# A change to a kernel

A Trainium2 kernel in Tile. Each change is traced through the code before it is run; then its result is given, and at the end why.

## The inputs

From the reference program:

~~~python
D_MODEL = 2048
BATCH = 1
SEQ = 256
DEPTH = 2
N_A_LAYERS = DEPTH // 2
N_B_LAYERS = DEPTH - N_A_LAYERS
EPS = 1e-6
GLA_HEADS = 4
GLA_KEY_DIM = D_MODEL // 2
GLA_VAL_DIM = D_MODEL
GLA_HEAD_K = GLA_KEY_DIM // GLA_HEADS
GLA_HEAD_V = GLA_VAL_DIM // GLA_HEADS
GLA_GATE_RANK = 16
GLA_GATE_NORMALIZER = 16.0
GLA_CHUNK = 64
MOBA_HEADS = 16
MOBA_HEAD_DIM = D_MODEL // MOBA_HEADS
MOBA_BLOCK = 256
MOBA_TOPK = 3
MOBA_Q_CHUNK = 32
REL_BUCKETS = 32
REL_MAX_DISTANCE = 128
FFN_HIDDEN = ((8 * D_MODEL // 3 + 255) // 256) * 256
CONV_WIDTH = 3
kernel_name = "yoco_gla_moba_convffn_t5bias"
_drawn_inputs = setup_inputs
def setup_inputs(seed: int = 0) -> dict:
    key = jax.random.key(seed)
    ks = jax.random.split(key, 21)
    f32 = jnp.float32
    def nrm(k, shape, scale):
        return jax.random.normal(k, shape, f32) * scale
    def gain(k, shape):
        return 1.0 + 0.02 * jax.random.normal(k, shape, f32)
    D, KD, VD, R = D_MODEL, GLA_KEY_DIM, GLA_VAL_DIM, GLA_GATE_RANK
    HD = MOBA_HEADS * MOBA_HEAD_DIM
    F = FFN_HIDDEN
    return {
        "x": nrm(ks[0], (BATCH, SEQ, D), 1.0),
        "gla_norm": gain(ks[1], (N_A_LAYERS, D)),
        "gla_w_in": nrm(ks[2], (N_A_LAYERS, D, 2 * KD + 2 * VD), D ** -0.5),
        "gla_gk_w1": nrm(ks[3], (N_A_LAYERS, D, R), D ** -0.5),
        "gla_gk_w2": nrm(ks[4], (N_A_LAYERS, R, KD), R ** -0.5),
        "gla_gk_b": nrm(ks[5], (N_A_LAYERS, KD), 0.1),
        "gla_o_norm": gain(ks[6], (N_A_LAYERS, GLA_HEAD_V)),
        "gla_w_out": nrm(ks[7], (N_A_LAYERS, VD, D), VD ** -0.5),
        "kv_norm": gain(ks[8], (D,)),
        "kv_w": nrm(ks[9], (D, 2 * HD), D ** -0.5),
        "k_norm_w": gain(ks[10], (MOBA_HEAD_DIM,)),
        "moba_norm": gain(ks[11], (N_B_LAYERS, D)),
        "moba_w_q": nrm(ks[12], (N_B_LAYERS, D, HD), D ** -0.5),
        "moba_q_norm": gain(ks[13], (N_B_LAYERS, MOBA_HEAD_DIM)),
        "moba_w_out": nrm(ks[14], (N_B_LAYERS, HD, D), HD ** -0.5),
        "rel_bias": nrm(ks[15], (REL_BUCKETS, MOBA_HEADS), 0.2),
        "ffn_norm": gain(ks[16], (DEPTH, D)),
        "ffn_w_up": nrm(ks[17], (DEPTH, D, 2 * F), D ** -0.5),
        "ffn_conv_w": nrm(ks[18], (DEPTH, CONV_WIDTH, 2 * F), CONV_WIDTH ** -0.5),
        "ffn_conv_b": nrm(ks[19], (DEPTH, 2 * F), 0.02),
        "ffn_w_down": nrm(ks[20], (DEPTH, F, D), F ** -0.5),
    }
def setup_inputs(seed=0):
    import zlib
    import numpy as np
    out = dict(_drawn_inputs(seed))
    spreads = {}
    factors = {'gla_o_norm': 4.389,
     'kv_norm': 8.0,
     'k_norm_w': 8.0,
     'moba_norm': 8.0,
     'moba_q_norm': 8.0,
     'ffn_norm': 3.051,
     'ffn_conv_b': 3.02,
     'rel_bias': 3.101}
    for name, (base, spread) in spreads.items():
        noise = np.random.default_rng([zlib.crc32(name.encode()), seed]).standard_normal(out[name].shape)
        drawn = base * np.exp(spread * noise) if base else spread * noise
        out[name] = __import__('jax').numpy.asarray(drawn.astype(out[name].dtype))
    for name, factor in factors.items():
        out[name] = (out[name] * factor).astype(out[name].dtype)
    return out
~~~

## The kernel

This version passes the check below. Parts that the changes do not touch are left out, as marked.

~~~python
import math
from contextlib import ExitStack, nullcontext
import concourse.bass as bass
import concourse.tile as tile
from concourse import mybir
from concourse._compat import with_exitstack
F32 = mybir.dt.float32
F32R = mybir.dt.float32r
I32 = mybir.dt.int32
AF = mybir.ActivationFunctionType
OP = mybir.AluOpType
AX = mybir.AxisListType
PSUM = bass.MemoryType.PSUM
DRAM = bass.MemoryType.DRAM
D = 2048
S = 256
KT = D // 128
NP = KT // 2
KD = 1024
VD = 2048
GH = 4
HV = VD // GH
MH = 16
F = 5632
FT = F // 128
EPS = 1e-6
NEG = -3.0e38
C_GN, C_KVN, C_MN, C_FN, C_ON, C_KN, C_QN, C_CW = 0, 16, 32, 48, 80, 84, 85, 86
C_CB = C_CW + 2 * 3 * 2 * FT
NC_COLS = C_CB + 2 * 2 * FT
def _order(text):
    return [(int(k.rstrip("+^")), k[len(k.rstrip("+^")):]) for k in text.split()]
LAG = 8
UP_LAG = (8, 11)
EARLY = (1, 3)
ASIDE = (5, 7, 9, 11, 13, 15, 16)
MADE = {5: 0, 17: (1, 4), 7: 1, 9: 2, 11: 3, 19: (4, 4), 13: 5, 15: 6, 16: 7, 12: 9, 14: 11, 10: 8, 8: 10, 18: 6, 6: 4}
FIRST = "0 1+ 2 3+ 4 5+ 7+ 6 9+ 11+ 8 13+ 15+ 10 16+ 17+ 18 19+ 12+ 14+ 20 21"
ORDERS = [[_order(FIRST), _order("0 2 4 6 1+ 3+ 5+ 7+ 9+ 11+ 13+ 18 15^ 14+ 16+ 17^ 19+ 12^ 10+ 8^ 20 21")],
          [_order(FIRST), _order("0 1+ 3+ 5+ 2 7+ 9+ 11+ 4 13^ 15+ 16+ 17^ 6+ 18^ 19+ 12^ 14+ 10^ 8+ 20 21")]]
def _tail(order):
    return min(3, len(order) - 1 - max(i for i, (_, seven) in enumerate(order) if seven))
class WeightStream:
    AHEAD = 2
    def __init__(self, tc, raw, parts):
        self.tc, self.nc, self.raw, self.parts = tc, tc.nc, raw, parts
        self.halves = []
        self.tiles, self.split = {}, {}
        self.n_dma = self.n_split = 0
        self.cuts, self.lead = {}, {}
        self.loads, self.holds, self.row = [], {}, None
        self.slot, self.first, self.x_low = None, None, None
    def _half(self, src, deep, far, home=""):
        self.halves.append((src, deep, far, home))
    @staticmethod
    def rows(w, g, c0, n=2048):
        return w[g, 128 * c0:128 * (c0 + n)].rearrange("(p c) -> p c", p=128)
    def add(self, w, g, cols, deep):
        for c0 in range(0, cols, 2048):
            n = min(2048, cols - c0)
            rows = self.rows(w, g, c0, n)
            for o in range(0, n, 1024):
                self._half(rows[:, o:o + 1024], deep, 7)
    def add_quads(self, w, g, order, parked):
        for i, (_, seven) in enumerate(order):
            rows = self.rows(w, g, 2048 * i)
            if seven:
                self._half(rows[:, 512:1024], True, 10)
                self._half(rows[:, 1024:2048], True, 10)
                for o in (0, 1024):
                    self._half(parked[g, i][:, o:o + 1024], True, 10, seven)
            else:
                for o in (0, 1024):
                    self._half(rows[:, o:o + 1024], True, 10)
    def buffer(self, name="wraw"):
        return self.raw.tile([128, 1024], F32, name=name, tag="half")
    def start(self, engine, dst, src):
        n = len(self.loads)
        with self.tc.issue_after(self.row) if self.row and n < 32 else nullcontext():
            d = engine.dma_start(dst, src)
        self.loads.append(d.ins)
        if engine is self.nc.sync:
            self.row = d.ins
        if n in self.holds:
            self.behind(d, self.holds[n])
        return d
    def behind(self, d, n):
        self.tc.add_manual_dep(d.ins, self.loads[n].name,
                               mybir.DependencyInfo(mybir.DependencyClass.Sync, mybir.DependencyReason.DATA))
    def _dma(self, upto):
        while self.n_dma < min(upto, len(self.halves)):
            n = self.n_dma
            src, _, _, home = self.halves[n]
            width = src.shape[1]
            t = self.slot([128, 1024], F32, "sums") if home == "^" else self.buffer("ahead" if home else "wraw")
            for a, b in self.cuts.get(n, ((0, width),)):
                self.load = self.start(self.nc.sync, t[:, a:b], src[:, a:b])
                for job in self.lead.get((n, a), ()):
                    job()
            self.tiles[n] = t[:, :width]
            self.n_dma += 1
    def prefetch(self, i):
        nc = self.nc
        while self.n_split < len(self.halves):
            n = self.n_split
            _, deep, far, _ = self.halves[n]
            if n > i + self.AHEAD + deep:
                break
            self._dma(n + 1)
            src = self.tiles.pop(n)
            hi = self.parts.tile([128, 1024], F32R, name="whi")
            lo = self.parts.tile([128, 1024], F32R, name="wlo")
            for a, b in ((0, 512), (512, 1024)) if n < 4 else ((0, src.shape[1]),):
                with self.tc.issue_after(self.first) if n + a else nullcontext():
                    self.high = nc.scalar.copy(hi[:, a:b], src[:, a:b])
                with nullcontext() if n + a else self.tc.issue_after(self.x_low):
                    self.low = nc.vector.tensor_sub(lo[:, a:b], src[:, a:b], hi[:, a:b].bitcast(F32))
            self.split[n] = (hi, lo)
            self.n_split += 1
            self._dma(n + 1 + far)
    def get(self, i, less=0):
        self.prefetch(i - less)
        return self.split.pop(i)
@with_exitstack
def trunk(ctx: ExitStack, tc: tile.TileContext, xT, cst, msk, w1p, w2a, w_k, w_qa, w_v2, w_v, w_gt, w_got2, w_got,
          w_up02, w_up0, w_dn0, w_kk, w_kv, w_mq2, w_mq, w_mot, w_up12, w_up1, w_dn1, rel, out):
    nc = tc.nc
    V, A, T = nc.vector, nc.scalar, nc.tensor
    keep = ctx.enter_context(tc.tile_pool(name="keep", bufs=1))
    big = ctx.enter_context(tc.tile_pool(name="big", bufs=32))
    raw = ctx.enter_context(tc.tile_pool(name="raw", bufs=10))
    parts = ctx.enter_context(tc.tile_pool(name="parts", bufs=4))
    tmp = ctx.enter_context(tc.tile_pool(name="tmp", bufs=6))
    small = ctx.enter_context(tc.tile_pool(name="small", bufs=2))
    acc_ps = ctx.enter_context(tc.tile_pool(name="acc_ps", bufs=3, space=PSUM))
    mis_ps = ctx.enter_context(tc.tile_pool(name="mis_ps", bufs=2, space=PSUM))
    dram = ctx.enter_context(tc.tile_pool(name="dram", bufs=1, space=DRAM))
    def slot(shape, dt, name):
        return big.tile(shape, dt, name=name, tag="slot")
    def temp(name, shape=(128, 2, S), dt=F32):
        return tmp.tile(list(shape), dt, name=name, tag="temp")
    def bank(name, shape):
        return mis_ps.tile(list(shape), F32, name=name, tag="bank")
    ws = WeightStream(tc, raw, parts)
    ahead = [[(g, i) for g, order in enumerate(orders) for i, (_, seven) in enumerate(order) if seven]
             for orders in ORDERS]
    parked = []
    for layer, todo in enumerate(ahead):
        t = dram.tile([len(todo), 128, 2048], F32, name=f"tsum{layer}")
        parked.append({at: t[n] for n, at in enumerate(todo)})
    plan = [(w_v2, 1, 16384), (w_k, 2, 8192), (w_qa, 2, 8192), (w_v, 2, 8192), (w_gt, 4, 8192), (w_got2, 1, 16384), (w_got, 2, 8192),
            (w_up02, 1, 16384), (w_up0, FT // 2 - 2, 8192), (w_dn0, 2, None),
            (w_mq2, 1, 16384), (w_mq, 2, 8192), (w_kk, 4, 8192), (w_kv, 4, 8192), (w_mot, 4, 8192),
            (w_up12, 1, 16384), (w_up1, FT // 2 - 2, 8192), (w_dn1, 2, None)]
    for w, groups, cols in plan:
        for g in range(groups):
            if cols:
                ws.add(w, g, cols, False)
            else:
                layer = int(w is w_dn1)
                ws.add_quads(w, g, ORDERS[layer][g], parked[layer])
    ws.slot = slot
    hs = [slot([128, 2, 2, S], F32, f"h{p}") for p in range(NP // 2)]
    h = [hs[p // 2][:, p % 2] for p in range(NP)]
    cs = keep.tile([128, NC_COLS], F32, name="cs")
    mk = keep.tile([128, 256], F32, name="mk")
    ones = keep.tile([128, 128], F32R, name="ones")
    one = keep.tile([128, 1], F32, name="one")
    kqw = keep.tile([128, 1], F32, name="kqw")
    mhalf = keep.tile([128, 8], F32, name="mhalf")
# ... lines 171 to 174 left out
    for _ in range(10):
        T.matmul(junk, ones, idle, start=True, stop=True)
    V.memset(one, 1.0)
    gn = keep.tile([128, KT], F32, name="gn")
    V.memset(mhalf, -0.5)
    def load_x(p):
        for i in range(2) if p == 0 else (slice(0, 2),):
            ws.start(nc.sync if p else A, h[p][:, i], xT[p].rearrange("a (b c) -> a b c", b=2)[:, i])
    ws.cuts = {n: ((0, 512), (512, 1024)) for n in range(2)}
    for p, at in ((0, (0, 0)), (1, (1, 512)), (2, (3, 0)), (3, (5, 0)), (4, (7, 0)), (5, (9, 0)), (6, (11, 0)),
                  (7, (13, 0))):
        ws.lead.setdefault(at, []).append(lambda p=p: load_x(p))
    w1f = slot([128, KT, 16], F32, "w1f")
    w2s = slot([17, KD], F32, "w2s")
    def load_rest():
        ws.holds.update((len(ws.loads) + i, 12) for i in range(4))
        ws.start(nc.sync, w1f.rearrange("a b c -> a (b c)"), w1p)
        ws.start(nc.sync, w2s, w2a)
        ws.start(nc.sync, cs, cst)
        ws.start(nc.sync, mk, msk)
    ws.lead[15, 0] = [load_rest]
    ws.lead[0, 0].append(lambda: nc.sync.dma_start(gn, cst[:, C_GN:C_GN + KT]))
    ws._dma(6)
    A.preload_act_table_set("natural_log_exp_and_others")
    ident = mk[:, 0:128]
    tri = mk[:, 128:256].bitcast(I32)
    def col(c):
        return gn[:, c - C_GN:c - C_GN + 1] if C_GN <= c < C_GN + KT else cs[:, c:c + 1]
    def make_xw(p, c, name):
        x = slot([128, 2, 2 * S], F32R, name)
        for i in range(2):
            n = col(c + 2 * p + i)
            if ws.x_low:
                hi = A.activation(x[:, i, :S], h[p][:, i, :], AF.Copy, scale=n)
                ws.first = ws.first or hi.ins
            else:
                V.tensor_scalar(x[:, i, :S], h[p][:, i, :], n, None, op0=OP.mult)
            low = V.scalar_tensor_tensor(x[:, i, S:], h[p][:, i, :], n, x[:, i, :S].bitcast(F32),
                                         op0=OP.mult, op1=OP.subtract)
            ws.x_low = ws.x_low or low.ins
        return x
    def add_squares(p, acc):
        if p == 0:
            A.activation(acc, h[p], AF.Square)
        else:
            sq = temp("hsq")
            A.activation(sq, h[p], AF.Square)
            V.tensor_add(acc, acc, sq)
    def rsqrt(dst, src, scale, shape):
        m = temp("rs_m", shape)
        V.tensor_scalar(m, src, scale, EPS, op0=OP.mult, op1=OP.add)
        y = temp("rs_y", shape)
        A.activation(y, m, AF.Ln)
        A.activation(y, y, AF.Exp, scale=-0.5)
        u = temp("rs_u", shape)
        A.activation(u, y, AF.Square)
        V.tensor_mul(u, u, m)
        V.tensor_scalar(u, u, -0.5, 1.5, op0=OP.mult, op1=OP.add)
        V.tensor_mul(dst, y, u)
    def spread_sum(ps, sq):
        halves_ = temp("sum_parts", dt=F32R)
        split(halves_[:, 0], halves_[:, 1], sq)
        for i in range(2):
            T.matmul(ps, ones, halves_[:, i], start=i == 0, stop=i == 1)
    def token_rstd(acc, columns):
        ps = bank("sum_h", (128, S + 2))
        V.tensor_add(acc[:, 0], acc[:, 0], acc[:, 1])
        spread_sum(ps[:, :S], acc[:, 0])
        n = S + 2 if columns else S
        if columns:
            sum_columns(ps[:, S:], acc)
        r = small.tile([128, S + 2], F32, name="rstd_h")
        rsqrt(r[:, :n], ps[:, :n], 1.0 / D, (128, n))
        return r[:, :S], r[:, S:]
    def sum_columns(ps, acc):
        for t in range(2):
            T.matmul(ps[:, t:t + 1], acc[:, 0, 128 * t:128 * t + 128], one, start=True, stop=True)
    def column_rstd(acc):
        ps = bank("sum_h", (128, 2))
        V.tensor_add(acc[:, 0], acc[:, 0], acc[:, 1])
        sum_columns(ps, acc)
        m, r = (small.tile([128, 2], F32, name=n) for n in ("mean_h", "col_h"))
        V.tensor_scalar(m, ps, 1.0 / D, EPS, op0=OP.mult, op1=OP.add)
        nc.gpsimd.tensor_tensor(r, m, mhalf[:, :2], op=OP.pow)
        return r
    cur = [0]
    later = []
    def after(steps, job):
        later.append((cur[0] + steps, job))
    def make_ahead(layer, w, steps):
        def work(at):
            two = [ws.buffer("ahead") for _ in range(2)]
            b12, b11, b22, b21 = (t[:, o:o + 512] for t in two for o in (0, 512))
            jobs = [lambda: V.tensor_sub(b22, b22, b12), lambda: V.tensor_sub(b12, b12, b11),
                    lambda: V.tensor_add(b11, b22, b11), lambda: V.tensor_sub(b21, b21, b11)]
            src = ws.rows(w, at[0], 2048 * at[1])
            for t, o in zip(two, (0, 1024)):
                with tc.issue_after(ws.load.ins):
                    nc.sync.dma_start(t, src[:, o:o + 1024])
            def turn(job):
                with tc.issue_after(ws.low.ins):
                    job()
            def store():
                for t, o in zip(two, (0, 1024)):
                    nc.gpsimd.dma_start(parked[layer][at][:, o:o + 1024], t)
            for i, job in enumerate(jobs):
                after(5 + i, lambda job=job: turn(job))
            after(8, store)
        for i, at in zip(steps, ahead[layer], strict=True):
            after(i, lambda at=at: work(at))
    def after_high():
        return tc.issue_after(ws.high.ins)
    def after_low():
        return tc.issue_after(ws.low.ins)
    def step(less=0):
        due = [job for at, job in later if at <= cur[0]]
        later[:] = [(at, job) for at, job in later if at > cur[0]]
        for job in due:
            job()
        halves_ = ws.get(cur[0], less)
        cur[0] += 1
        return halves_
    def gemm_tok(xs, groups=1):
        out_ = [acc_ps.tile([128, 2, 512], F32, name="acc") for _ in range(groups)]
        for q0 in range(0, KT, 2):
            for ps in out_:
                hi, lo = step()
                for ks in ((0,), (1,)) if cur[0] < 5 and groups > 1 else ((0, 1),):
                    tiles_ = [(q0 + k, t, k * 512) for k in ks for t in range(2)]
                    for x0 in (0, S):
                        for kt, t, c in tiles_:
                            T.matmul(ps[:, t, :], xs(kt)[:, x0 + 128 * t:x0 + 128 * t + 128], hi[:, c:c + 512],
                                     start=kt == 0 and x0 == 0, stop=False)
                    for kt, t, c in tiles_:
                        T.matmul(ps[:, t, :], xs(kt)[:, 128 * t:128 * t + 128], lo[:, c:c + 512],
                                 start=False, stop=kt == KT - 1)
        ws.prefetch(cur[0])
        return out_ if groups > 1 else out_[0]
    def square(y, x, spread=False):
        def row(m, copy):
            xs_ = x[32 * m:32 * m + 32].rearrange("a t (n c b) -> a n t c b", c=4, b=32)
            for c in range(4):
                copy(y[32 * c:32 * c + 32, :, :, 32 * m:32 * m + 32], xs_[:, :, :, c])
        def row_behind(m):
            with after_high():
                row(m, A.copy)
        for m in range(4):
            if spread:
                after(2 + m, lambda m=m: row_behind(m))
            else:
                row(m, nc.gpsimd.tensor_copy)
    def squares(name, xs):
        x, y = slot([128, 2, 512], F32, name + "T"), slot([128, 4, S], F32, name)
        for t in range(2):
            with after_low():
                V.transpose(x[:, t], xs[t])
        square(y.rearrange("p n (t s) -> p n t s", t=2), x, True)
        return y
    def rows(xs):
        return lambda kt: xs[kt // 2][:, kt % 2, :]
    def bc(r):
        return r[:, None, :S].to_broadcast([128, 2, S])
    def split(dst_hi, dst_lo, src):
        A.copy(dst_hi, src)
        V.tensor_sub(dst_lo, src, dst_hi.bitcast(F32))
    class Norm:
        def __init__(self, c, name, rows=True, columns=False):
            self.c, self.name, self.rows, self.columns, self.xs = c, name, rows, columns, {}
            self.acc = keep.tile([128, 2, S], F32, name="acc_sq", tag="acc_sq")
        def operand(self, p):
            self.xs[p] = make_xw(p, self.c, self.name)
        def feed(self, p):
            self.operand(p)
            add_squares(p, self.acc)
        def close(self):
            if self.rows:
                self.rstd, self.col = token_rstd(self.acc, self.columns)
            else:
                self.col = column_rstd(self.acc)
    make_ahead(0, w_dn0, [24 + 9 * i for i in range(len(ahead[0]))])
    nrm = Norm(C_GN, "xw", columns=True)
    for p in range(2):
        nrm.operand(p)
    for p in range(2, NP):
        after(2 * p - 3, lambda p=p: nrm.operand(p))
    for p in range(NP):
        after(8 + p, lambda p=p: first_squares(p))
    after(17, nrm.close)
    def first_squares(p):
        with tc.issue_after(ws.high.ins):
            add_squares(p, nrm.acc)
    xs = rows(nrm.xs)
    vg0 = [slot([128, 2, 512], F32R, f"vg0{hd}") for hd in range(GH)]
    vg1 = [slot([128, 2, 512], F32, f"vg1{i}") for i in range(2)]
    vg = [(vg0[hd], vg1[hd // 2][:, hd % 2, :]) for hd in range(GH)]
    def v_out(v, ps, n):
        r0, r1 = (n.col[:, t:t + 1] for t in range(2))
        A.activation(v[0][:, 0, :], ps[:, 0, :], AF.Copy, scale=r0)
        V.scalar_tensor_tensor(v[0][:, 1, :], ps[:, 0, :], r0, v[0][:, 0, :].bitcast(F32),
                               op0=OP.mult, op1=OP.subtract)
        A.activation(v[1], ps[:, 1, :], AF.Copy, scale=r1)
    def mix(out_, v, n, ph, pl, p1):
        vh, vl = v[0][:, 0, n:n + 128], v[0][:, 1, n:n + 128]
        T.matmul(out_, vh, ph, start=True, stop=False)
        T.matmul(out_, vh, pl, start=False, stop=False)
        T.matmul(out_, vl, ph, start=False, stop=False)
        T.matmul(out_[:, 128:], v[1][:, n:n + 128], p1, start=False, stop=True)
    w1s = [slot([128, 8, 128], F32R, f"w1s{i}") for i in range(2)]
    w2t = slot([81, KD], F32R, "w2t")
# ... lines 384 to 395 left out
    def gate_rank():
        zps = bank("z", (128, 512))
        for kt in range(KT):
            T.matmul(zps, w1s[kt // 8][:, kt % 8, :], xs(kt), start=kt == 0, stop=kt == KT - 1)
        zt, zl = temp("zt", (16, S)), temp("zl", (16, S))
        A.copy(zt, zps[:16, S:])
        A.copy(zl, zps[32:48, :S])
        V.tensor_add(zt, zt, zl)
        V.tensor_add(zt, zt, zps[:16, :S])
        V.tensor_mul(zaug[:16, :], zt, nrm.rstd[:16, :S])
        A.copy(zst[0:17], zaug)
        A.copy(zst[32:49], zaug)
        V.tensor_sub(zst[64:81], zaug, zst[0:17].bitcast(F32))
    def gate_logits(hd):
        gp = bank("gk", (128, 2, S))
        for i in range(2):
            T.matmul(gp[:, i, :], w2t[:, (2 * hd + i) * 128:(2 * hd + i + 1) * 128], zst,
                     start=True, stop=True)
        gp = gp.rearrange("p a b -> p (a b)")
        A.activation(la[hd // 2][:, hd % 2], gp, AF.Abs)
        A.activation(ng[hd // 2][:, hd % 2], gp, AF.Relu, scale=-1.0 / 16.0)
    def gate_decay(i):
        A.activation(la[i], la[i], AF.Exp, scale=-1.0)
        A.activation(la[i], la[i], AF.Ln, bias=1.0)
        V.scalar_tensor_tensor(la[i], la[i], -1.0 / 16.0, ng[i], op0=OP.mult, op1=OP.subtract)
        for j in range(2):
            V.tensor_tensor_scan(bt[i][:, j], smask, la[i][:, j], 0.0, OP.mult, OP.add)
    def gate_split():
        for i in range(2):
            split(w1s[i][:, :, :16], w1s[i][:, :, 32:48], w1f[:, 8 * i:8 * i + 8, :])
        A.copy(w2t[0:17], w2s)
        A.copy(w2t[64:81], w2s)
        V.tensor_sub(w2t[32:49], w2s, w2t[0:17].bitcast(F32))
    after(12, gate_split)
# ... lines 430 to 432 left out
    for i in range(2):
        after(24 + 3 * i, lambda i=i: gate_decay(i))
    for hd, ps in enumerate(gemm_tok(xs, 2)):
        after(2 * hd + 1, lambda hd=hd, ps=ps: v_out(vg[hd], ps, nrm))
    def chunks(t):
        return t.rearrange("p a (c j) -> p a c j", j=64)
    def tiles(t):
        return t.rearrange("p a (c j) -> p a c j", j=128)
    kie, qq, dec = [], [], []
    def turned(ps, name, scale):
        us = [temp(name, (128, 512)) for _ in range(2)]
        for t in range(2):
            with after_high():
                A.activation(us[t], ps[:, t, :], AF.Copy, scale=scale[:, t:t + 1])
        return squares(name, us)
    def key(hd, k):
        b = bcum[hd]
        d = small.tile([128, 2, 4], F32, name="dec", bufs=4)
# ... lines 451 to 453 left out
        qk = slot([128, 2, 2 * S], F32, "qq")
        eb = temp("eb")
        with after_high():
            A.activation(eb, b, AF.Exp, scale=-1.0)
        with after_low():
            V.tensor_mul(ke[:, :, :, 0, :], tiles(k), tiles(eb))
        A.copy(ke[:, :, :, 1, 64:], ke[:, :, :, 0, 64:])
        db = temp("db")
        V.tensor_sub(chunks(db), last.to_broadcast([128, 2, 4, 64]), chunks(b))
        A.activation(db, db, AF.Exp)
# ... lines 464 to 469 left out
    def key_turn(g, ps):
        y = turned(ps, "k", nrm.col)
        for i in range(2):
            after(LAG + i, lambda i=i: key(2 * g + i, y[:, 2 * i:2 * i + 2]))
    for g in range(2):
        ps = gemm_tok(xs)
        after(0, lambda g=g, ps=ps: key_turn(g, ps))
    att = slot([128, 2, 512], F32, "att")
# ... lines 478 to 481 left out
    def gla_scores(hd):
        ke, qk = kie[hd], qq[hd]
        sp = bank("sT", (128, 384))
        jobs = [(0, 64, lambda a: ke[:, a, 0, 0, :], 0), (64, 128, lambda a: ke[:, a, 0, 1, :], 64),
                (128, 256, lambda a: qk[:, a, 384:512], 256),
                (256, 320, lambda a: ke[:, a, 1, 0, :], 128), (320, 384, lambda a: ke[:, a, 1, 1, :], 192)]
        for c0, c1, lhs, q0 in jobs:
            for a in range(2):
                T.matmul(sp[:, c0:c1], lhs(a), qk[:, a, q0:q0 + c1 - c0], start=a == 0, stop=a == 1)
        at = att[:, hd % 2, :]
        for c0 in (0, 256):
            V.copy_predicated(at[:, c0:c0 + 128], tri, sp[:, c0:c0 + 128])
        A.copy(at[:, 128:256], sp[:, 128:256])
        split(attr[:, hd % 2, 0], attr[:, hd % 2, 1], at[:, 0:256])
    def gla_values(hd):
        at, v = att[:, hd % 2, :], vg[hd]
        o = slot([128, 4, S], F32, "o")
        sq = slot([128, 4, S], F32, "osq")
        for c in range(2):
            op = bank("oT", (128, 2, S))
            for i in range(2):
                n = (2 * c + i) * 128
                mix(op[:, i, :], v, n, attr[:, hd % 2, 0], attr[:, hd % 2, 1], at[:, 256:384])
            A.copy(o[:, 2 * c:2 * c + 2, :], op)
            A.activation(sq[:, 2 * c:2 * c + 2, :], op, AF.Square)
        V.tensor_add(sq[:, 0:2, :], sq[:, 0:2, :], sq[:, 2:4, :])
        V.tensor_add(sq[:, 0, :], sq[:, 0, :], sq[:, 1, :])
        heads[hd]["o"], heads[hd]["sq"] = o, sq
    def gla_norm(hd):
        sq = heads[hd].pop("sq")
        rp = bank("sum_o", (128, S))
        spread_sum(rp, sq[:, 0, :])
        r = rstd_o[:, hd, :]
        rsqrt(r, rp, 1.0 / HV, (128, S))
        heads[hd]["r"] = r
    def query(hd, q):
        eb = temp("eb")
        with after_high():
            A.activation(eb, bcum[hd], AF.Exp)
        qk = qq[hd]
        with after_low():
            V.tensor_mul(qk[:, :, :S], q, eb)
        A.copy(qk[:, :, 256:320], qk[:, :, 128:192])
        V.tensor_mul(qk[:, :, 320:384], qk[:, :, 192:256], dec[hd][:, :, 2:3].to_broadcast([128, 2, 64]))
        for lag, job in ((2, gla_scores), (9 if hd == 3 else 4, gla_values), (11 if hd == 3 else 6, gla_norm)):
            after(lag, lambda job=job, hd=hd: job(hd))
    qcol = small.tile([128, 2], F32, name="qcol", bufs=1)
    def query_turn(g, ps):
        if g == 0:
            V.tensor_scalar(qcol, nrm.col, 1.0 / 16.0, None, op0=OP.mult)
        y = turned(ps, "q", qcol)
        for i in range(2):
            after(LAG + i, lambda i=i: query(2 * g + i, y[:, 2 * i:2 * i + 2]))
    for g in range(2):
        ps = gemm_tok(xs)
        after(0, lambda g=g, ps=ps: query_turn(g, ps))
    for hd in (2, 3):
        ps = gemm_tok(xs)
        after(0, lambda hd=hd, ps=ps: v_out(vg[hd], ps, nrm))
    go = {}
    def gate_out(p, g):
        hd, c = p // 2, p % 2
        with after_low():
            V.tensor_mul(g, g, bc(heads[hd]["r"]))
        for i in range(2):
            V.scalar_tensor_tensor(g[:, i, :], heads[hd]["o"][:, 2 * c + i, :], col(C_ON + 2 * c + i),
                                   g[:, i, :], op0=OP.mult, op1=OP.mult)
        gx = slot([128, 2, 2 * S], F32R, "go")
        split(gx[:, :, :S], gx[:, :, S:], g)
        go[p] = gx
    def gate_turn(g, ps):
        us = [temp("g", (128, 512)) for _ in range(2)]
        for t in range(2):
            A.activation(us[t], ps[:, t, :], AF.Silu, scale=nrm.col[:, t:t + 1])
        y = squares("gate", us)
        for i in range(2):
            after(LAG + i, lambda i=i: gate_out(2 * g + i, y[:, 2 * i:2 * i + 2]))
    for g in range(4):
        ps = gemm_tok(xs)
        after(0, lambda g=g, ps=ps: gate_turn(g, ps))
    def project(xs, kts, norms, two):
        def join(p, y):
            with after_low():
                V.tensor_add(h[p], h[p], y)
            for n in norms:
                n.feed(p)
        def turn(g, ps):
            y = squares("out", [ps[:, t, :] for t in range(2)])
            for i in range(2):
                after(LAG + i, lambda i=i: join(2 * g + i, y[:, 2 * i:2 * i + 2]))
        for g, ps in enumerate(gemm_tok(xs, 2) if two else ()):
            after(3 * g, lambda g=g, ps=ps: turn(g, ps))
        for g in (2, 3) if two else range(4):
            ps = gemm_tok(xs)
            after(0, lambda g=g, ps=ps: turn(g, ps))
        for n in norms:
            after(LAG + 3, n.close)
    combos, rooms_of = {}, {}
    rooms = []
    aside = dram.tile([2, len(ASIDE), 128, 768], F32R, name="aside")
    def room(k, hid_k, kept):
        n = len(combos)
        if n % 4 < 3:
            rooms.append(slot([128, 4, 2, 128], F32R, "comb"))
            combos[k] = [(rooms[-1][:, f, 0], rooms[-1][:, f, 1]) for f in range(3)]
        else:
            combos[k] = [(c[:, 3, 0], c[:, 3, 1]) for c in rooms[-3:]]
        combos[k].append((hid_k[:, 0, 128:S], hid_k[:, 0, S + 128:]) if kept else
                         (rooms[-1][:, 3, 0], rooms[-1][:, 3, 1]))
        return rooms[-1] if n % 4 < 3 else None
    def sums(halves_):
        (a0, a1), (b0, b1) = halves_
        t = temp("comb", (128, 4, 128))
        V.tensor_add(t[:, 0], a1, b1)
        V.tensor_sub(t[:, 1], t[:, 0], a0)
        V.tensor_sub(t[:, 2], a0, a1)
        V.tensor_sub(t[:, 3], b0, t[:, 1])
        return t
    def combine(k, hid_k, halves_, kept=True):
        own = room(k, hid_k, kept) if k not in combos else rooms_of[k]
        t = sums(halves_)
        if own is not None and not kept:
            return split(own[:, :, 0], own[:, :, 1], t)
        if own is not None:
            split(own[:, 0:3, 0], own[:, 0:3, 1], t[:, 0:3])
        else:
            for f in range(3):
                split(*combos[k][f], t[:, f])
        split(*combos[k][3], t[:, 3])
    def put_aside(layer, k, hid_k, halves_):
        t = sums(halves_)
        c = slot([128, 3, 2, 128], F32R, "aside")
        split(c[:, :, 0], c[:, :, 1], t[:, 0:3])
        nc.gpsimd.dma_start(aside[layer, ASIDE.index(k)], c.rearrange("a b c d -> a (b c d)"))
        split(hid_k[:, 0, 128:S], hid_k[:, 0, S + 128:], t[:, 3])
    def take_back(layer, k, hid_k):
        own = room(k, hid_k, True)
        nc.gpsimd.dma_start(own[:, 0:3].rearrange("a b c d -> a (b c d)"), aside[layer, ASIDE.index(k)])
    def combine_parts(k, hid, kept):
        t = temp("whole")
        with tc.issue_after(ws.low.ins):
            V.tensor_add(t, hid[k][:, :, :S], hid[k][:, :, S:])
        combine(k, hid[k], [(t[:, i, :128], t[:, i, 128:]) for i in range(2)], kept)
    def ffn(layer, nrm, then):
        xs = rows(nrm.xs)
        hid = []
        combos.clear()
        cw = C_CW + layer * 3 * 2 * FT
        cb = C_CB + layer * 2 * FT
        def turn_up(g, ps):
            x = slot([128, 2, 512], F32, "uT")
            us = [temp("up", (128, 512)) for _ in range(2)]
            for t in range(2):
                with after_high():
                    A.activation(us[t], ps[:, t, :], AF.Copy, scale=nrm.col[:, t:t + 1])
                with after_low():
                    V.transpose(x[:, t], us[t])
            y = slot([128, 2, 2, S], F32, "up")
            square(y.rearrange("p j i (t s) -> p (j i) t s", t=2), x, g < 19)
            for jj in range(2):
                after(UP_LAG[jj], lambda jj=jj: conv(g, jj, y[:, jj]))
        def conv(g, jj, t):
            j = 2 * g + jj
            au = temp("au")
            for i in range(2):
                n = i * FT + j
                with after_high():
                    A.activation(au[:, i, :], t[:, i, :], AF.Identity, bias=col(cb + n),
                                 scale=col(cw + 2 * 2 * FT + n))
# ... lines 651 to 658 left out
        def gate(g, jj, au):
            with after_high():
                A.activation(au[:, 0, :], au[:, 0, :], AF.Silu)
            with after_low():
                V.tensor_mul(au[:, 0, :], au[:, 0, :], au[:, 1, :])
            if jj == 0:
                hid.append(slot([128, 2, 2 * S], F32R, "hid"))
            split(hid[g][:, jj, :S], hid[g][:, jj, S:], au[:, 0, :])
            whole[jj] = (au[:, 0, :128], au[:, 0, 128:])
            if jj and (g in EARLY or g in ASIDE):
                two = [whole[0], whole[1]]
                after(1, lambda: combine(g, hid[g], two) if g in EARLY else put_aside(layer, g, hid[g], two))
        whole = {}
        for g, ps in enumerate(gemm_tok(xs, 2)):
            after(7 * g, lambda g=g, ps=ps: turn_up(g, ps))
        for g in range(2, FT // 2):
            ps = gemm_tok(xs)
            after(max(8 - g // 2, 0), lambda g=g, ps=ps: turn_up(g, ps))
        then(hid)
    def down(layer, hid, ready, jobs):
        sevens = [{k for k, seven in order if seven} for order in ORDERS[layer]]
        done = set(EARLY)
        for b, order in enumerate(ORDERS[layer]):
            new = [k for k, seven in order if seven and k not in done]
            done |= set(new)
            todo = dict(jobs.get(b, {}))
            for k in MADE:
                if k not in new:
                    continue
                kept = k in sevens[-1]
# ... lines 689 to 695 left out
            low = acc_ps.tile([128, 2, 512], F32, name="acc")
# ... lines 697 to 702 left out
            def prods(*todo):
                w = step()
                for n, _, _ in todo:
                    if n not in p:
                        two = acc_ps.tile([128, 2, 512], F32, name="acc")
                        p.update({n: two[:, 0], {1: 6, 5: 7}[n]: two[:, 1]})
                for xi, wi in ((0, 0), (1, 0), (0, 1)):
                    for n, x, f in todo:
                        left[n] -= 1
                        T.matmul(p[n], x[xi], w[wi][:, 512 * f:512 * f + 512], start=n not in begun, stop=left[n] == 0)
                        begun.add(n)
            def part(k, i, t):
                x = hid[k][:, i, 128 * t:]
                return x[:, :128], x[:, S:S + 128]
            def comb(k, f):
                return combos[k][f]
            last = max(i for i, (k, seven) in enumerate(order) if seven)
            tail = [k for k, _ in order[len(order) - _tail(order):]]
            for i, (k, seven) in enumerate(order[:len(order) - len(tail)]):
                for job in todo.get(i, ()):
                    job()
# ... lines 724 to 732 left out
                if i == last:
                    sums = ready(b, p)
            for f, (n0, n1) in enumerate(((2, 4), (3, 8))):
                for i, k in enumerate(tail):
                    for job in todo.get((f, i), ()):
                        job()
                    prods(*((n, part(k, a, t), a) for a in range(2) for n, t in ((n0, 0), (n1, 1))))
                if f:
                    ws.prefetch(cur[0])
                sums(f, (n0, n1))
    def u_sums(p, r):
        u3 = temp("u3", (128, 512))
        if r is None:
            r = [temp(f"c{i}", (128, 512)) for i in (0, 1)] + [u3, temp("c3", (128, 512))]
            A.copy(r[0], p[1])
            V.tensor_add(r[1], r[0], p[6])
            V.tensor_add(u3, r[1], p[7])
            V.tensor_add(r[1], r[1], p[5])
            V.tensor_add(r[3], u3, p[5])
            return r
        u2 = temp("u2", (128, 512))
        A.copy(u2, p[1])
        V.tensor_add(r[0], r[0], p[1])
        V.tensor_add(u2, u2, p[6])
# ... lines 757 to 763 left out
    hscr = dram.tile([2, 128, D], F32, name="hscr")
    def turn_h(p):
        x = temp("hT", (128, 2, 8, 32))
        with tc.issue_after(ws.low.ins):
            V.transpose(x.rearrange("p i q b -> p (i q b)"), h[p].rearrange("p i s -> p (i s)"))
        to = hscr.rearrange("t (q a) d -> a (t q) d", a=32)
        for m in range(4):
            for i in range(2):
                c0 = 256 * p + 128 * i + 32 * m
                with tc.issue_after(ws.load.ins):
                    nc.sync.dma_start(to[:, :, c0:c0 + 32], x[32 * m:32 * m + 32, i])
    def last_down(hid):
        def ready(b, p):
            r = []
            for t in range(2):
                for c in range(2):
                    x = temp("res", (128, 512))
                    nc.gpsimd.dma_start(x, hscr[t, :, 1024 * b + 512 * c:1024 * b + 512 * c + 512])
                    r.append(x)
            u_sums(p, r)
            def end(c, ns):
                for t, n in enumerate(ns):
                    x = r[2 * t + c]
                    V.tensor_add(x, x, p[n])
                    c0 = 1024 * b + 512 * c
                    (A if n == 8 else nc.sync).dma_start(out[t, :, c0:c0 + 512], x)
            return end
        down(1, hid, ready, {})
    hspill = dram.tile([NP, 128, 2 * S], F32, name="hspill")
    def park(p):
        nc.gpsimd.dma_start(hspill[p], h[p].rearrange("a b c -> a (b c)"))
    def first_down(hid, nrm):
        rscr = dram.tile([4, 2, 2, 32, 4, 256], F32, name="rscr")
        sums_back = {}
        def ready(b, p):
            r = u_sums(p, None)
            def end(c, ns):
                for t, n in enumerate(ns):
                    V.tensor_add(r[2 * t + c], r[2 * t + c], p[n])
                xs = [temp("rT", (128, 512)) for _ in range(2)]
                for f in range(2):
                    for t in range(2):
# ... lines 806 to 814 left out
        def store(q, xs):
            for f in range(2):
                for m in range(4):
                    with tc.issue_after(ws.load.ins):
                        nc.sync.dma_start(rscr[q // 2, f, :, :, m].rearrange("c b x -> b c x"),
                                          xs[f][32 * m:32 * m + 32].rearrange("b (c x) -> b c x", c=2))
        def fetch(q):
            sums_back[q] = y = temp("rsum", (128, 512))
            with tc.issue_after(ws.load.ins):
                nc.sync.dma_start(y.rearrange("p (m x) -> p m x", m=4),
                                  rscr[q // 2, :, :, :, :, 128 * (q % 2):128 * (q % 2) + 128]
                                  .rearrange("f c b m x -> (f c b) m x"))
        def back(q):
            x = h[q].rearrange("p i (t m a) -> p (i t) m a", t=2, a=32)
            V.tensor_add(x, x, sums_back[q].rearrange("p (m f a) -> p f m a", m=4, a=32))
        def load_back(m):
            hs[m] = slot([128, 2, 2, S], F32, "h")
            for q in (2 * m, 2 * m + 1):
                h[q] = hs[m][:, q % 2]
                nc.gpsimd.dma_start(h[q], hspill[q].rearrange("a (b c) -> a b c", b=2))
# ... lines 835 to 839 left out
        def last_back(q):
            back(q)
            nrm.feed(q)
        down(0, hid, ready, {1: jobs})
        after(10, nrm.close)
    n_ffn = Norm(C_FN, "xw", rows=False)
    project(rows(go), KT, [n_ffn], True)
    for p in range(NP):
        after(6 + 2 * p, lambda p=p: park(p))
    n_q = Norm(C_MN, "xw", rows=False, columns=True)
    ffn(0, n_ffn, lambda hid: first_down(hid, n_q))
    with tc.issue_after(ws.low.ins):
        V.scalar_tensor_tensor(kqw, col(C_KN), 128.0 ** -0.5, col(C_QN), op0=OP.mult, op1=OP.mult)
    bias = []
    bscr = dram.tile([MH, 384], F32, name="bscr")
    def bias_rows():
        rl = small.tile([MH, 32], F32, name="rl", bufs=1)
        nc.gpsimd.dma_start(rl, rel)
        def rows_():
            brow = temp("brow", (MH, 384))
            nc.gpsimd.memset(brow, NEG)
            nc.gpsimd.tensor_copy(brow[:, 127:143], rl[:, 0:16])
            for bucket, d0, d1 in _buckets()[16:]:
                nc.gpsimd.tensor_copy(brow[:, 127 + d0:127 + d1], rl[:, bucket:bucket + 1].to_broadcast([MH, d1 - d0]))
            after(2, lambda: nc.gpsimd.dma_start(bscr, brow))
        after(3, rows_)
    def bias_tile(g):
        t = slot([128, 4, S], F32, "bias")
        s = bscr[:]
        nc.gpsimd.dma_start(t, bass.AP(tensor=s.tensor, offset=s.offset + 4 * g * 384,
                                       ap=[[1, 128], [384, 4], [1, S]]))
        bias.append(t)
    qkscr = dram.tile([8, 4, 32, 4, 256], F32, name="qkscr")
    turns = iter(range(8))
    def head_norm(ps, name):
# ... lines 875 to 882 left out
        ss = small.tile([128, 8], F32, name="ss")
# ... lines 884 to 886 left out
        rr, step = small.tile([128, 8], F32, name="rr"), small.tile([128, 8], F32, name="rstep")
        u = t_.rearrange("p c n t b -> p (n t) c b")
        def root():
            with after_high():
                if not qf[1:]:
                    A.preload_act_table_set("natural_log_exp_and_others")
                A.activation(rr, ss, AF.Ln)
                A.activation(rr, rr, AF.Exp, scale=-0.5)
        def scale():
            with after_low():
                V.scalar_tensor_tensor(step, rr, -0.5, rr, op0=OP.mult, op1=OP.mult)
                V.tensor_mul(step, step, ss)
                V.scalar_tensor_tensor(rr, step, 1.5, rr, op0=OP.add, op1=OP.mult)
                V.tensor_mul(u, u, rr[:, :, None, None].to_broadcast([128, 8, 4, 32]))
        def turn_squares():
            flat, x_ = t_.rearrange("p c n t b -> p (c n t b)"), x.rearrange("p c x -> p (c x)")
            for i in (0, 512):
                with after_low():
                    V.transpose(x_[:, i:i + 512], flat[:, i:i + 512])
        def store():
            for m in range(4):
                with tc.issue_after(ws.load.ins):
                    nc.sync.dma_start(qkscr[n, :, :, m].rearrange("c b x -> b c x"), x[32 * m:32 * m + 32])
        def load():
            with tc.issue_after(ws.load.ins):
                nc.sync.dma_start(y, qkscr[n].rearrange("c b m x -> (c b) (m x)"))
# ... lines 913 to 918 left out
    def tokens(x):
        return x.rearrange("p n (m i) -> p n m i", i=32)
    def query_part(y, c, whole, halves_):
        heads_ = y[:, 2 * c:2 * c + 2]
        hi, lo = halves_[:, :, 0, :], halves_[:, :, 1, :]
        with after_high():
            A.activation(tokens(whole[:, 2 * c:2 * c + 2, :]), heads_[:, :, 0], AF.Copy, scale=kqw)
            A.activation(tokens(hi), heads_[:, :, 1], AF.Copy, scale=kqw)
        with after_low():
            for i in range(2):
                a, b = (x[:, i].rearrange("p (m i) -> p m i", i=32) for x in (lo, hi.bitcast(F32)))
                V.scalar_tensor_tensor(a, heads_[:, i, 1], kqw, b, op0=OP.mult, op1=OP.subtract)
    def key_part(y, c, halves_):
        heads_ = y[:, 2 * c:2 * c + 2].rearrange("p n t m i -> p (n t) m i")
        hi, lo = (halves_[:, i].rearrange("p n (t m i) -> p (n t) m i", t=2, i=32) for i in range(2))
        with after_high():
            A.copy(hi, heads_)
        with after_low():
            V.tensor_sub(lo, heads_, hi.bitcast(F32))
    qf, kf, ox = [], [], []
    pts = [None] * MH
    p0s, p1s = [], []
    def softmax(hd):
        (q0, q1), (k0, k1) = qf[hd // 4], kf[hd // 4]
        q1, k1 = q1[hd // 2 % 2][:, hd % 2], k1[hd // 2 % 2][:, :, hd % 2]
        sp = bank("s", (128, 384))
        T.matmul(sp[:, 0:128].rearrange("p (m i) -> p m i", i=32), q0[:, hd % 4, :], k0[:, hd % 4, 0],
                 start=True, stop=True)
        for i, (a, b) in enumerate(((0, 0), (0, 1), (1, 0))):
            T.matmul(sp[:, 128:384], q1[:, a, :], k1[:, b, :], start=i == 0, stop=i == 2)
        s = temp("s", (128, 384))
        st = small.tile([128, 4], F32, name="st")
        bt = bias[hd // 4][:, hd % 4, :]
        for t, (c0, c1) in enumerate(((0, 128), (128, 384))):
            n = c1 - c0
            rev = bass.AP(tensor=bt.tensor, offset=bt.offset + n - 1, ap=[bt.ap[0], [-1, n]])
# ... lines 955 to 958 left out
        V.reciprocal(st[:, 2:4], st[:, 2:4])
        for t, (c0, c1) in enumerate(((0, 128), (128, 384))):
            V.tensor_scalar(s[:, c0:c1], s[:, c0:c1], st[:, 2 + t:3 + t], None, op0=OP.mult)
        pts[hd] = s
    turned = dram.tile([MH, 12, 32, 128], F32, name="turned")
    def turn(hd):
        t = slot([128, 2, 384], F32, "pT")
        with tc.issue_after(ws.low.ins):
            V.transpose(t[:, 0], pts[hd])
        to = turned[hd].rearrange("f b (m a) -> m b f a", a=32)
        for m in range(4):
            nc.gpsimd.dma_start(to[m], t[32 * m:32 * m + 32, 0].rearrange("b (f a) -> b f a", a=32))
        nc.gpsimd.dma_start(t[:, 1].rearrange("k (j q) -> k j q", j=3),
                            turned[hd].rearrange("(j f) b q -> (f b) j q", f=4))
        pts[hd] = t[:, 1]
    def weights(hd):
        tp = pts[hd]
        if hd % 8 == 0:
            p1s.append(slot([128, 8, 128], F32, "p1"))
        if hd % 2 == 0:
            p0s.append(slot([128, 2, 2, S], F32R, "p0"))
        with tc.issue_after(ws.high.ins):
            split(p0s[-1][:, hd % 2, 0], p0s[-1][:, hd % 2, 1], tp[:, :256])
            A.copy(p1s[-1][:, hd % 8], tp[:, 256:])
    def values(v, p):
        op = bank("o", (128, 2, S))
        for i in range(2):
            hd = 2 * p + i
            p0 = p0s[p][:, i]
            mix(op[:, i, :], v, (hd % 4) * 128, p0[:, 0], p0[:, 1], p1s[hd // 8][:, hd % 8])
        o = slot([128, 2, 2 * S], F32R, "ox")
        split(o[:, :, :S], o[:, :, S:], op)
        ox.append(o)
    xkv = []
    make_ahead(1, w_dn1, [6, 14, 22, *range(80, 123, 6), *range(128, 291, 9)])
    after(8, bias_rows)
    for g, at in enumerate((20, 21, 28, 29)):
        after(at, lambda g=g: bias_tile(g))
    for p in range(NP):
        after(26 + p, lambda p=p: xkv.append(make_xw(p, C_KVN, "xkv")))
    xs = rows(n_q.xs)
    q8 = []
    def query(g, ps):
        y = head_norm(ps, "q")
        if g % 2 == 0:
            q8.append(slot([128, 8, 128], F32, "q0"))
        q1 = slot([128, 4, 2, 128], F32R, "q1")
        f = (q8[-1][:, g % 2 * 4:g % 2 * 4 + 4], (q1[:, 0:2], q1[:, 2:4]))
        qf.append(f)
        for c in range(2):
            after(13 + c, lambda y=y, c=c, f=f: query_part(y, c, f[0], f[1][c]))
    for g, ps in enumerate(gemm_tok(xs, 2)):
        after(3 * g, lambda g=g, ps=ps: query(g, ps))
    for g in (2, 3):
        ps = gemm_tok(xs)
        after(0, lambda g=g, ps=ps: query(g, ps))
    xs = rows(xkv)
    for g in range(4):
        ps = gemm_tok(xs)
        y = head_norm(ps, "k")
        k1 = []
        kf.append((y, k1))
        for c in range(2):
            def part(y=y, c=c, k1=k1):
                k1.append(slot([128, 2, 2, S], F32R, f"k1{c}"))
                key_part(y, c, k1[c])
            after(13 + c, part)
        for i in range(4):
            after(17 + i, lambda i=i, g=g: softmax(4 * g + i))
            after(19 + i, lambda i=i, g=g: turn(4 * g + i))
            after(27 + i, lambda i=i, g=g: weights(4 * g + i))
    for g in range(4):
        ps = gemm_tok(xs)
        if g % 2 == 0:
            vm1 = slot([128, 2, 512], F32, "vm1")
        v = (slot([128, 2, 512], F32R, "vm0"), vm1[:, g % 2, :])
        v_out(v, ps, n_q)
        for c in range(2):
            after(2 + c, lambda v=v, p=2 * g + c: values(v, p))
    n_ffn = Norm(C_FN + KT, "xw", rows=False)
    project(rows(ox), KT, [n_ffn], False)
    for p in range(NP):
        after(9 + 10 * p, lambda p=p: turn_h(p))
    ffn(1, n_ffn, last_down)
def _chunks(w):
    import numpy as np
    g, _, n = w.shape
    full = n // 2048 * 2048
    body = w[:, :, :full].reshape(g, 128, full // 2048, 2048).transpose(0, 2, 1, 3).reshape(g, -1)
    return np.ascontiguousarray(np.concatenate([body, w[:, :, full:].reshape(g, -1)], axis=1))
def _groups(w, width):
    k, n = w.shape
    return _chunks(w.reshape(k // 128, 128, n // width, width).transpose(2, 1, 0, 3)
                   .reshape(n // width, 128, -1))
def _both_groups(w):
    k, _ = w.shape
    return _chunks(w.reshape(k // 256, 2, 128, 2, 512).transpose(2, 0, 3, 1, 4).reshape(1, 128, -1))
def _quads(w, orders):
# ... lines 1057 to 1060 left out
    rows_ = []
    for g, order in enumerate(orders):
        n_tail = _tail(order)
        body = np.concatenate([q[g][:, k][:, [1, 0, 2, 3] if seven else [0, 1, 2, 3]].reshape(128, -1)
# ... lines 1065 to 1069 left out
def _interleaved(w):
    k, n = w.shape
    return w.reshape(k, 2, n // 256, 128).transpose(0, 2, 1, 3).reshape(k, n)
def _buckets():
    import numpy as np
    d = np.arange(257)
    big = 16 + (np.log(np.maximum(d, 1).astype(np.float32) / np.float32(16))
                / np.float32(math.log(8.0)) * np.float32(16)).astype(np.int32)
    b = np.where(d < 16, d, np.minimum(big, 31)).tolist()
    starts = [d for d in range(257) if d in (0, 256) or b[d] != b[d - 1]]
    return [(b[d0], d0, d1) for d0, d1 in zip(starts, starts[1:])]
def kernel(**inputs):
# ... lines 1082 to 1085 left out
    def cols(v):
        return np.ascontiguousarray(v.reshape(-1, 128).T)
    def slab(t):
        return np.ascontiguousarray(t.reshape(NP, 2, 128, S).transpose(0, 2, 1, 3)).reshape(NP, 128, 2 * S)
# ... lines 1090 to 1097 left out
    arrays = {
        "xT": slab(np.ascontiguousarray(a["x"][0].T)),
        "cst": np.ascontiguousarray(cst),
        "msk": np.ascontiguousarray(msk),
        "w1p": np.ascontiguousarray(a["gla_gk_w1"][0].reshape(KT, 128, 16).transpose(1, 0, 2)).reshape(128, -1),
        "w2a": np.ascontiguousarray(np.concatenate([a["gla_gk_w2"][0], a["gla_gk_b"]], axis=0)),
        "w_k": _groups(win[:, KD:2 * KD], 512),
# ... lines 1105 to 1122 left out
    }
    nc = bacc.Bacc("TRN2", target_bir_lowering=False, num_devices=1, dynamic_dma_scratch_size=2048)
    args = [nc.dram_tensor(n, v.shape, mybir.dt.from_np(v.dtype), kind="ExternalInput").ap()
            for n, v in arrays.items()]
    args.append(nc.dram_tensor("out_0_dram", (2, 128, D), F32, kind="ExternalOutput").ap())
# ... lines 1128 to 1133 left out
~~~

## The check

Each version is built for the chip and then run in the instruction-level simulator with its race detector on. The run must end, and the outputs must be finite and agree with the reference within bounds. A version can fail by a data race, a semaphore race, a deadlock, NaN or inf, wrong values, a read of memory that it has not written, or a refusal by the build. The simulator fills memory that was never written with NaN and refuses most reads of bytes that still belong to an earlier tile. Tile gives a tile its slot at its first write; tiles of one tag take their slots in the order in which the code first writes them, while other ready work may be reordered; a deadlock over slots is found when the kernel is built. The race detector takes semaphore waits and drains, with what follows from them, as order. Queue order serves between TensorE's matmuls and transposes, except in the row-tile case below; on another engine it does not order a compute instruction's write after an earlier compute instruction's read, whatever the distance. It also counts as data races, when nothing orders them, two engines on one PSUM bank and 32-partition quadrant, reads included; two matmuls from different row tiles of one tiling mode into one bank and quadrant; and two Pool instructions in which different Q7 cores both read or both write the same 16 partitions, the cores being counted from each operand's start partition. A wait on an engine's compute instruction covers its earlier compute instructions. Most reads of SBUF or PSUM bytes last written under another tensor's name are refused, padding included.

## Change 1, to the kernel above

~~~diff
--- before.py
+++ after.py
@@ -294,6 +294,21 @@
         halves_ = ws.get(cur[0], less)
         cur[0] += 1
         return halves_
+    def gemm_rows(xs):
+        ps = acc_ps.tile([128, 2, 512], F32, name="acc")
+        for q0 in range(0, KT, 2):
+            hi, lo = step()
+            for w, x0 in ((hi, 0), (hi, S), (lo, 0)):
+                for k in range(2):
+                    for turn in range(2):
+                        for r in range(2):
+                            t, p = (r + turn) % 2, 64 * r
+                            c = x0 + 128 * t
+                            T.matmul(ps[:, t, :], xs(q0 + k)[p:p + 64, c:c + 128], w[p:p + 64, 512 * k:512 * k + 512],
+                                     start=q0 + k + x0 + turn == 0 and w is hi,
+                                     stop=q0 + k == KT - 1 and turn == 1 and w is lo)
+        ws.prefetch(cur[0])
+        return ps
     def gemm_tok(xs, groups=1):
         out_ = [acc_ps.tile([128, 2, 512], F32, name="acc") for _ in range(groups)]
         for q0 in range(0, KT, 2):
@@ -572,7 +587,7 @@
         for g, ps in enumerate(gemm_tok(xs, 2) if two else ()):
             after(3 * g, lambda g=g, ps=ps: turn(g, ps))
         for g in (2, 3) if two else range(4):
-            ps = gemm_tok(xs)
+            ps = gemm_tok(xs) if two or g else gemm_rows(xs)
             after(0, lambda g=g, ps=ps: turn(g, ps))
         for n in norms:
             after(LAG + 3, n.close)
~~~

### Trace

1. The diff, hunk by hunk.
- Hunk 1 adds `gemm_rows(xs)`: one `acc_ps` tile `acc` of [128, 2, 512] fp32, one `step()` per pair of K-tiles, and matmuls whose operands are 64-partition slices `p:p + 64`, with new `start` and `stop` expressions. It touches the two banks `ps[:, 0, :]` and `ps[:, 1, :]`, the `whi` and `wlo` tiles, and the tiles behind `xs`.
- Hunk 2 makes `project` call `gemm_rows` when `two` is false and `g` is 0.

2. Which call reaches the new code? `project(rows(go), KT, [n_ffn], True)` has `two` true and stays on `gemm_tok`. `project(rows(ox), KT, [n_ffn], False)` runs g = 0..3, and `two or g` is false only at g = 0. So `gemm_rows` runs once, on the `ox` tiles and the first group of `w_mot`.

3. Does the weight stream stay in step? `range(0, KT, 2)` gives 8 calls of `step()`, the same 8 as `gemm_tok` with `groups=1`; the group has 8192 columns, 8 halves of 1024. The closing `ws.prefetch(cur[0])` is kept. One `acc` tile of 4096 bytes per partition, two banks, is taken as before, so pool use, `cur` and the `after` jobs do not move.

4. Who writes the operands? `values` writes `o = slot([128, 2, 2 * S], F32R, "ox")` over all 128 partitions with `split(o[:, :, :S], o[:, :, S:], op)`. The last two `values` jobs are set by `after(2 + c, ...)` and come due at the third and fourth `step()` of the new loop, appending `ox[6]` and `ox[7]`. Trip q0 reads `ox[q0 // 2]`, so these are first needed on the seventh and eighth trips. `hi` and `lo` are written whole in `prefetch`. Every read has a writer under the same name earlier in the trace.

5. Shapes and bounds. `c = x0 + 128 * t` is at most 256 + 128 = 384, and 384 + 128 = 512 is the width of `xs(kt)`. `512 * k + 512` is at most 1024, the width of `w`. The stationary operand is [64, 128], the moving one [64, 512], the output [128, 512] fp32, exactly one bank. Both operands start at the same partition, 0 or 64. The Trainium skill, "TensorE: Matmul & The Clock Gate", says the row of the tile position must match where both operands start, at 0, 32, 64 or 96, and the column must match the output's start partition, here 0. The operands are legal.

6. The inner loops by hand, for q0 = 0, w = hi, x0 = 0. Bank X is `ps[:, 0, :]`, bank Y is `ps[:, 1, :]`.
- M1: k 0, turn 0, r 0: t 0, rows 0-63, bank X, start true.
- M2: k 0, turn 0, r 1: t 1, rows 64-127, bank Y, start true.
- M3: k 0, turn 1, r 0: t 1, rows 0-63, bank Y, start false.
- M4: k 0, turn 1, r 1: t 0, rows 64-127, bank X, start false.
- M5: k 1, turn 0, r 0: t 0, rows 0-63, bank X.
- M6: k 1, turn 0, r 1: t 1, rows 64-127, bank Y.
The bank sequence is X, Y, Y, X, X, Y, Y, X and the row tile alternates 0, 64, 0, 64. The pattern is the same on the middle trip q0 = 6 and the last trip q0 = 14: 24 matmuls per trip, 192 in all.

7. Are the flags right? `q0 + k + x0 + turn == 0 and w is hi` holds only for M1 and M2, the first write to each bank. Each covers all four quadrants of its own bank, so neither clears the bits of the other. At (lo, 0), q0 = 0, k = 0, turn = 0 the sum is zero but `w is hi` is false, so there is no second clear. `stop` holds at q0 = 14, k = 1, turn = 1, w = lo, for r = 0 (bank Y) and r = 1 (bank X), which are the last writes to each. The flags are sound.

8. Is the sum complete? For each (w, x0, k), bank X receives rows 0-63 (turn 0) and rows 64-127 (turn 1), and bank Y receives rows 64-127 and then rows 0-63. The three products high·hi, low·hi and high·lo match those of `gemm_tok`. Executed one at a time, the loop yields the same values up to rounding order.

9. Are the writes into one bank ordered? M2 and M3 are neighbours on TensorE. M2 uses the row tile at partition 64 and M3 the one at partition 0; both are 64 rows by 128 columns, so one tiling mode. Both write bank Y on partitions 0-127, all four quadrants. M4 and M5 are the same case on bank X, and M1 and M4 also share bank X from different row tiles. The alternation of `t` separates banks only within one turn; at each change of `turn` or `k` the next matmul lands on the bank that the other row tile is writing.

10. Does queue order close this? The TensorE page states that matmuls start and end in program order, but also that matmuls on different row groups run concurrently, starting about 4 ns apart. M3 streams 512 columns into bank Y while M2 is still streaming its own 512. The Trainium skill, "PSUM — Partial Sum Buffer", says different row tiles cannot use one bank at the same time, that software has to synchronise them, and that such a pair raised the collision error on trn2 at four or more columns. The check likewise excludes row tiles from queue order and counts this pair as a data race.

11. Does any wait stand between M2 and M3? `gemm_rows` holds no manual dependency, drain or barrier. Tile gives two TensorE instructions on one bank queue order only, and both row tiles share one tile `ps` rather than having one each. M3 reads `ox[0]` and `hi` on other partitions and may wait on ScalarE or VectorE writers, but those instructions do not depend on M2, so such a wait does not cover it. `step()` is called only once per 24 matmuls. The pair is unordered in every schedule.

12. Remaining places. The neighbours before M1 are full 128-row matmuls and `mix` matmuls into `mis_ps` banks, another pool. The reader `turn(g, ps)` runs `V.transpose(x[:, t], xs[t])` on `ps` after the last writes, a cross-engine dependency that Tile guards with a semaphore, and a wait on the last matmul covers the earlier ones. No new slot or tag appears, so no new cycle over slots arises. Whether fp32r operands bring a further limit on 64-row tiles, the Trainium skill does not say.

13. Weighing. Operands, bounds, flags, writers and space all close, so the build is expected to accept the kernel, with a small chance left for a builder check of its own. The fault that is certain is the pair M2 and M3, repeated throughout the 192 matmuls. Wrong sums on the chip would follow from it and rank behind it. The forecast is a data race on a PSUM bank of `acc`, reported at the first trip of `gemm_rows`.

Verdict before the run: it fails with a data race (chance of passing: 6 in 100).

### Result

The version failed with a data race.

~~~text
PsumBankConflict: PSUM bank conflict (core 0): PE WRITE(acc_12753) and the earlier PE WRITE(acc_12753) both use PSUM bank 5, partitions 0-31, and nothing orders them: the earlier instruction is PE instruction #6040 and engine PE is only synchronized with PE instructions through #5998. PSUM collision: two Tensor Engine matmuls from different row tiles (stationary operands at SBUF partitions 64 and 0, tiling mode 64x128) write the same PSUM bank quadrant (partitions 0-127 and 0-127) without ordering. The PE array runs different row tiles of one tiling mode concurrently; on trn2 this is NRT error 1004 (PSUM_COLLISION) at 4 or more fp32 columns per matmul and silently wrong sums at 1-2 columns.
Prior Instruction I-12755 :  PE Matmult out=[dt.float32@acc_12753_set+512:[[1024, 128], [1, 512]]] in=[dt.float32r@whi_12706_set+65536:[[1024, 64], [1, 512]], dt.float32r@ox_12059_set+65664:[[1024, 64], [1, 128]]] start_tensor_calc=True stop_tensor_calc=False tile_size=(64, 128) tile_position=(64, 0) 
Current Instruction I-12756 :  PE Matmult out=[dt.float32@acc_12753_set+512:[[1024, 128], [1, 512]]] in=[dt.float32r@whi_12706_set:[[1024, 64], [1, 512]], dt.float32r@ox_12059_set+128:[[1024, 64], [1, 128]]] start_tensor_calc=False stop_tensor_calc=False tile_size=(64, 128) tile_position=(0, 0) 
~~~

## Trying a fix

Steps 9 to 11 found it: I-12755 is M2 (partition 64, `start` true) and I-12756 is M3 (partition 0, `start` false), both on `acc_12753_set+512`, bank Y. Each row tile needs its own banks, with the two partial sums added after the last matmul.

~~~diff
--- before.py
+++ after.py
@@ -296,18 +296,23 @@
         return halves_
     def gemm_rows(xs):
-        ps = acc_ps.tile([128, 2, 512], F32, name="acc")
+        sides = [acc_ps.tile([128, 2, 512], F32, name="acc") for _ in range(2)]
         for q0 in range(0, KT, 2):
             hi, lo = step()
             for w, x0 in ((hi, 0), (hi, S), (lo, 0)):
                 for k in range(2):
-                    for turn in range(2):
+                    for t in range(2):
                         for r in range(2):
-                            t, p = (r + turn) % 2, 64 * r
+                            p = 64 * r
                             c = x0 + 128 * t
-                            T.matmul(ps[:, t, :], xs(q0 + k)[p:p + 64, c:c + 128], w[p:p + 64, 512 * k:512 * k + 512],
-                                     start=q0 + k + x0 + turn == 0 and w is hi,
-                                     stop=q0 + k == KT - 1 and turn == 1 and w is lo)
+                            T.matmul(sides[r][:, t, :], xs(q0 + k)[p:p + 64, c:c + 128],
+                                     w[p:p + 64, 512 * k:512 * k + 512],
+                                     start=q0 + k + x0 == 0 and w is hi,
+                                     stop=q0 + k == KT - 1 and w is lo)
         ws.prefetch(cur[0])
-        return ps
+        for t in range(2):
+            part = temp("side", (128, 512))
+            A.copy(part, sides[1][:, t, :])
+            V.tensor_add(sides[0][:, t, :], sides[0][:, t, :], part)
+        return sides[0]
     def gemm_tok(xs, groups=1):
         out_ = [acc_ps.tile([128, 2, 512], F32, name="acc") for _ in range(groups)]
~~~

Rows 0-63 now write only `sides[0]` and rows 64-127 only `sides[1]`, four banks in all, each with one start and one stop. The adds have one PSUM input and write fp32. Two of the three `acc` buffers are live, the next group takes the third, and `v_out` has read the earlier ones. Two short `temp` tiles are added. The remaining risk is a slot or ordering effect of the copy and add around the prefetch. Chance of passing: 88 in 100.

The patched version passed the check.

The run confirms that the build and check accept one `acc` tile per row tile, joined by `A.copy` and `V.tensor_add`; it does not show the pairs overlapping, and the patched version was not run on a chip. The patch cures the fault and keeps the 64-row operands. It gives up a second `acc` buffer during the loop and adds two copies and two adds. No other printed place uses such row tiles.

## Why change 1 failed

The rule is the one that step 10 cites: different row tiles of the array may not use one PSUM bank at the same time, and software must order them. In the passing kernel `gemm_tok` writes the same kind of `acc` banks with 128-row operands, which form a single row tile, so queue order serves.

The fault would matter on a chip too: the PSUM page that step 10 cites reports error 1004 measured on trn2 for such pairs; the failing version was not run on a chip.

The trace in hindsight. Step 9 decided it, and steps 10 and 11 closed queue order and waits; these three hold.

Step 13's warning of wrong sums on the chip was not tested.

The results settle the doubt that steps 12 and 13 left about the build: it accepts fp32r operands on 64-row tiles, and the patched version's outputs agree with the reference within the bounds.

To carry over. When a change slices matmul operands into row tiles (here at partitions 0 and 64), list bank, quadrants and row tile for each matmul, not only for neighbours: where two row tiles of one tiling mode write the same bank and quadrant, the writes need an order such as a semaphore wait between them, or a PSUM tile per row tile, because TensorE queue order does not serve there.
